# Re-timing of the beta/gamma row transpose and the token-column step within the QKV phase

A Trainium2 kernel in raw Bass, reviewed for correctness before it was run.

## The reference

~~~python
import math
import jax
import jax.numpy as jnp
from jax import lax
import numpy as np
D_MODEL = 2048
BATCH = 1
SEQ = 256
DEPTH = 1
DEC_BATCH = 8
DEC_SEQ = 8
PAST_LEN = 2048
PAGE_SIZE = 128
LRU_WIDTH = D_MODEL // 2
LRU_BLOCKS = 16
LRU_BLOCK = LRU_WIDTH // LRU_BLOCKS
LRU_C = 8.0
CONV_WIDTH = 4
DN_HEAD_DIM = 128
DN_HEADS = (D_MODEL // 2) // DN_HEAD_DIM
DN_DK = DN_HEAD_DIM
DN_DV = DN_HEAD_DIM
DN_QK = DN_HEADS * DN_DK
DN_VW = DN_HEADS * DN_DV
DN_CHUNK = 64
POOL_WIDTH = D_MODEL // 2
POOL_WINDOWS = (2, 4, 8, 16)
POOL_GROUPS = 4
POOL_GROUP = POOL_WIDTH // POOL_GROUPS
POOL_BUF = 15
D_FF = 4 * D_MODEL
EPS = 1e-6
IN_SPLITS = (LRU_WIDTH, LRU_WIDTH, DN_QK, DN_QK, DN_VW, DN_VW, DN_HEADS, DN_HEADS, POOL_WIDTH, D_MODEL, D_MODEL, D_MODEL)
D_IN = sum(IN_SPLITS)
kernel_name = 'hybrid_rglru_deltanet_pool_step'
def rmsnorm(x, gain):
    xf = x.astype(jnp.float32)
    y = xf * lax.rsqrt(jnp.mean(xf * xf, axis=-1, keepdims=True) + EPS)
    return (y * gain.astype(jnp.float32)).astype(x.dtype)
def split_cols(p):
    outs = []
    start = 0
    for w in IN_SPLITS:
        outs.append(p[..., start:start + w])
        start += w
    return outs
def causal_dwconv(x, buf, w, b=None):
    full = jnp.concatenate([buf.astype(x.dtype), x], axis=1)
    T = x.shape[1]
    y = sum(full[:, j:j + T] * w[j].astype(x.dtype) for j in range(CONV_WIDTH))
    if b is not None:
        y = y + b.astype(x.dtype)
    return y, full[:, T:]
def _lin_combine(c1, c2):
    a1, b1 = c1
    a2, b2 = c2
    return a1 * a2, a2 * b1 + b2
def rg_lru(x, w_a, b_a, w_x, b_x, lam, h0):
    B, T, _ = x.shape
    f32 = jnp.float32
    xf = x.astype(f32)
    xb = xf.reshape(B, T, LRU_BLOCKS, LRU_BLOCK)
    r = jax.nn.sigmoid(jnp.einsum('btnc,ncd->btnd', xb, w_a.astype(f32)).reshape(B, T, LRU_WIDTH) + b_a.astype(f32))
    i = jax.nn.sigmoid(jnp.einsum('btnc,ncd->btnd', xb, w_x.astype(f32)).reshape(B, T, LRU_WIDTH) + b_x.astype(f32))
    log_a = -LRU_C * r * jax.nn.softplus(-lam.astype(f32))
    a = jnp.exp(log_a)
    bterm = jnp.sqrt(-jnp.expm1(2.0 * log_a)) * (i * xf)
    bterm = bterm.at[:, 0].add(a[:, 0] * h0.astype(f32))
    _, h = lax.associative_scan(_lin_combine, (a, bterm), axis=1)
    return h, h[:, -1]
def l2norm(x):
    return x * lax.rsqrt(jnp.sum(x * x, axis=-1, keepdims=True) + EPS)
def gated_delta_rule(q, k, v, beta, g, s0):
    B, T, H, DK = q.shape
    DV = v.shape[-1]
    C = DN_CHUNK if T >= DN_CHUNK else T
    n = -(-T // C)
    pad = n * C - T
    def prep(a):
        a = jnp.pad(a, [(0, 0), (0, pad)] + [(0, 0)] * (a.ndim - 2))
        a = a.reshape((B, n, C) + a.shape[2:])
        return jnp.moveaxis(a, (1, 3), (0, 2))
    q, k, v, beta, g = prep(q), prep(k), prep(v), prep(beta), prep(g)
    gamma = jnp.cumsum(g, axis=-1)
    incl = jnp.tril(jnp.ones((C, C), dtype=bool))
    strict = jnp.tril(jnp.ones((C, C), dtype=bool), k=-1)
    decay = jnp.exp(jnp.where(incl, gamma[..., :, None] - gamma[..., None, :], -jnp.inf))
    kk = jnp.einsum('nbhik,nbhjk->nbhij', k, k)
    a_mat = jnp.eye(C, dtype=jnp.float32) + jnp.where(strict, beta[..., None] * decay * kk, 0.0)
    eg = jnp.exp(gamma)
    rhs = jnp.concatenate([beta[..., None] * v, (beta * eg)[..., None] * k], axis=-1)
    sol = lax.linalg.triangular_solve(a_mat, rhs, left_side=True, lower=True, unit_diagonal=True)
    u_c, wk_c = sol[..., :DV], sol[..., DV:]
    qk = jnp.einsum('nbhik,nbhjk->nbhij', q, k) * decay
    qg = q * eg[..., None]
    kd = k * jnp.exp(gamma[..., -1:] - gamma)[..., None]
    g_last = jnp.exp(gamma[..., -1])
    def step(s, inp):
        qg_c, kd_c, uc, wkc, qk_c, gl_c = inp
        w = uc - jnp.einsum('bhck,bhkv->bhcv', wkc, s)
        o = jnp.einsum('bhck,bhkv->bhcv', qg_c, s) + jnp.einsum('bhij,bhjv->bhiv', qk_c, w)
        s = gl_c[..., None, None] * s + jnp.einsum('bhck,bhcv->bhkv', kd_c, w)
        return s, o
    s_last, o = lax.scan(step, s0, (qg, kd, u_c, wk_c, qk, g_last))
    o = jnp.moveaxis(o, (0, 2), (1, 3)).reshape(B, n * C, H, DV)[:, :T]
    return o, s_last
def multiscale_pool(u, buf, past_len, w_pool, scale):
    B, T, _ = u.shape
    f32 = jnp.float32
    P = POOL_BUF
    full = jnp.concatenate([buf.astype(f32), u.astype(f32)], axis=1)
    cs = jnp.concatenate([jnp.zeros((B, 1, POOL_WIDTH), f32), jnp.cumsum(full, axis=1)], axis=1)
    pos = jnp.arange(T) + 1 + past_len
    means = []
    for gi, w in enumerate(POOL_WINDOWS):
        c0 = gi * POOL_GROUP
        c1 = c0 + POOL_GROUP
        s = cs[:, P + 1:P + 1 + T, c0:c1] - cs[:, P + 1 - w:P + 1 - w + T, c0:c1]
        cnt = jnp.minimum(pos, w).astype(f32)
        means.append(s / cnt[None, :, None])
    pooled = jnp.concatenate(means, axis=-1)
    d = (pooled - full[:, P:]).reshape(B, T, POOL_GROUPS, POOL_GROUP)
    y = jnp.einsum('btgc,gcd->btgd', d, w_pool.astype(f32)).reshape(B, T, POOL_WIDTH) * scale.astype(f32)
    return y.astype(u.dtype), full[:, T:].astype(u.dtype)
def layer(x, past_len, h0, lru_buf, s0, dn_buf, pool_buf,
          norm_mix, w_in, lru_conv_w, lru_conv_b, lru_gate_a_w, lru_gate_a_b, lru_gate_x_w, lru_gate_x_b,
          lru_lambda, dn_conv_w, dn_a_log, dn_dt_bias, dn_norm_w, pool_w, pool_scale,
          w_br_lru, w_br_dn, w_br_pool, w_out, norm_mlp, w_up, w_down):
    B, T, _ = x.shape
    f32 = jnp.float32
    xn = rmsnorm(x, norm_mix)
    xl, gl, q, k, v, z, b_raw, a_raw, u_pool, g_lru, g_dn, g_pool = split_cols(xn @ w_in)
    xl, new_lru_buf = causal_dwconv(xl, lru_buf, lru_conv_w, lru_conv_b)
    h, h_last = rg_lru(xl, lru_gate_a_w, lru_gate_a_b, lru_gate_x_w, lru_gate_x_b, lru_lambda, h0)
    o_lru = (h * jax.nn.gelu(gl.astype(f32))).astype(x.dtype)
    qkv, new_dn_buf = causal_dwconv(jnp.concatenate([q, k, v], axis=-1), dn_buf, dn_conv_w)
    qkv = jax.nn.silu(qkv.astype(f32))
    qh = l2norm(qkv[..., :DN_QK].reshape(B, T, DN_HEADS, DN_DK)) * (DN_DK ** -0.5)
    kh = l2norm(qkv[..., DN_QK:2 * DN_QK].reshape(B, T, DN_HEADS, DN_DK))
    vh = qkv[..., 2 * DN_QK:].reshape(B, T, DN_HEADS, DN_DV)
    beta = jax.nn.sigmoid(b_raw.astype(f32))
    g = -jnp.exp(dn_a_log.astype(f32)) * jax.nn.softplus(a_raw.astype(f32) + dn_dt_bias.astype(f32))
    o, s_last = gated_delta_rule(qh, kh, vh, beta, g, s0.astype(f32))
    o = o * lax.rsqrt(jnp.mean(o * o, axis=-1, keepdims=True) + EPS) * dn_norm_w.astype(f32)
    o = o * jax.nn.silu(z.astype(f32).reshape(B, T, DN_HEADS, DN_DV))
    o_dn = o.reshape(B, T, DN_VW).astype(x.dtype)
    o_pool, new_pool_buf = multiscale_pool(u_pool, pool_buf, past_len, pool_w, pool_scale)
    merged = (jax.nn.sigmoid(g_lru) * (o_lru @ w_br_lru)
              + jax.nn.sigmoid(g_dn) * (o_dn @ w_br_dn)
              + jax.nn.sigmoid(g_pool) * (o_pool @ w_br_pool))
    x = x + merged @ w_out
    hm = jnp.square(jax.nn.relu(rmsnorm(x, norm_mlp) @ w_up))
    x = x + hm @ w_down
    return x, (h_last, new_lru_buf, s_last, new_dn_buf, new_pool_buf)
def setup_inputs(seed: int = 0) -> dict:
    key = jax.random.key(seed)
    ks = iter(jax.random.split(key, 40))
    f32 = jnp.float32
    L = DEPTH
    dn_conv_ch = 2 * DN_QK + DN_VW
    def nrm(shape, scale):
        return jax.random.normal(next(ks), shape, f32) * scale
    x_prompt = nrm((BATCH, SEQ, D_MODEL), 1.0)
    x_sample = nrm((DEC_BATCH, DEC_SEQ, D_MODEL), 1.0)
    state_lru_h = nrm((L, DEC_BATCH, LRU_WIDTH), 0.5)
    state_lru_conv = nrm((L, DEC_BATCH, CONV_WIDTH - 1, LRU_WIDTH), 1.0)
    state_dn_s = nrm((L, DEC_BATCH, DN_HEADS, DN_DK, DN_DV), 0.05)
    state_dn_conv = nrm((L, DEC_BATCH, CONV_WIDTH - 1, dn_conv_ch), 1.0)
    state_pool = nrm((L, DEC_BATCH, POOL_BUF, POOL_WIDTH), 1.0)
    norm_mix = 1.0 + nrm((L, D_MODEL), 0.02)
    w_in = nrm((L, D_MODEL, D_IN), D_MODEL ** -0.5)
    lru_conv_w = nrm((L, CONV_WIDTH, LRU_WIDTH), CONV_WIDTH ** -0.5)
    lru_conv_b = nrm((L, LRU_WIDTH), 0.02)
    lru_gate_a_w = nrm((L, LRU_BLOCKS, LRU_BLOCK, LRU_BLOCK), LRU_BLOCK ** -0.5)
    lru_gate_a_b = nrm((L, LRU_WIDTH), 0.02)
    lru_gate_x_w = nrm((L, LRU_BLOCKS, LRU_BLOCK, LRU_BLOCK), LRU_BLOCK ** -0.5)
    lru_gate_x_b = nrm((L, LRU_WIDTH), 0.02)
    a0 = jax.random.uniform(next(ks), (L, LRU_WIDTH), f32, 0.9, 0.999)
    lru_lambda = jnp.log(a0) - jnp.log1p(-a0)
    dn_conv_w = nrm((L, CONV_WIDTH, dn_conv_ch), CONV_WIDTH ** -0.5)
    dn_a_log = jnp.log(jax.random.uniform(next(ks), (L, DN_HEADS), f32, 1.0, 16.0))
    dt = jnp.exp(jax.random.uniform(next(ks), (L, DN_HEADS), f32, math.log(1e-3), math.log(1e-1)))
    dn_dt_bias = dt + jnp.log(-jnp.expm1(-dt))
    dn_norm_w = 1.0 + nrm((L, DN_DV), 0.02)
    pool_w = nrm((L, POOL_GROUPS, POOL_GROUP, POOL_GROUP), POOL_GROUP ** -0.5)
    pool_scale = 1.0 + nrm((L, POOL_WIDTH), 0.02)
    w_br_lru = nrm((L, LRU_WIDTH, D_MODEL), LRU_WIDTH ** -0.5)
    w_br_dn = nrm((L, DN_VW, D_MODEL), DN_VW ** -0.5)
    w_br_pool = nrm((L, POOL_WIDTH, D_MODEL), POOL_WIDTH ** -0.5)
    w_out = nrm((L, D_MODEL, D_MODEL), D_MODEL ** -0.5)
    norm_mlp = 1.0 + nrm((L, D_MODEL), 0.02)
    w_up = nrm((L, D_MODEL, D_FF), D_MODEL ** -0.5)
    w_down = nrm((L, D_FF, D_MODEL), D_FF ** -0.5)
    norm_final = 1.0 + nrm((D_MODEL,), 0.02)
    return {'x_prompt': x_prompt, 'x_sample': x_sample,
            'state_lru_h': state_lru_h, 'state_lru_conv': state_lru_conv, 'state_dn_s': state_dn_s,
            'state_dn_conv': state_dn_conv, 'state_pool': state_pool,
            'norm_mix': norm_mix, 'w_in': w_in, 'lru_conv_w': lru_conv_w, 'lru_conv_b': lru_conv_b,
            'lru_gate_a_w': lru_gate_a_w, 'lru_gate_a_b': lru_gate_a_b, 'lru_gate_x_w': lru_gate_x_w,
            'lru_gate_x_b': lru_gate_x_b, 'lru_lambda': lru_lambda, 'dn_conv_w': dn_conv_w,
            'dn_a_log': dn_a_log, 'dn_dt_bias': dn_dt_bias, 'dn_norm_w': dn_norm_w, 'pool_w': pool_w,
            'pool_scale': pool_scale, 'w_br_lru': w_br_lru, 'w_br_dn': w_br_dn, 'w_br_pool': w_br_pool,
            'w_out': w_out, 'norm_mlp': norm_mlp, 'w_up': w_up, 'w_down': w_down, 'norm_final': norm_final}
def reference(x_prompt, x_sample, state_lru_h, state_lru_conv, state_dn_s, state_dn_conv, state_pool,
              norm_mix, w_in, lru_conv_w, lru_conv_b, lru_gate_a_w, lru_gate_a_b, lru_gate_x_w, lru_gate_x_b,
              lru_lambda, dn_conv_w, dn_a_log, dn_dt_bias, dn_norm_w, pool_w, pool_scale,
              w_br_lru, w_br_dn, w_br_pool, w_out, norm_mlp, w_up, w_down, norm_final):
    f32 = jnp.float32
    bp = x_prompt.shape[0]
    dt = x_prompt.dtype
    p_h0 = jnp.zeros((bp, LRU_WIDTH), f32)
    p_lru_buf = jnp.zeros((bp, CONV_WIDTH - 1, LRU_WIDTH), dt)
    p_s0 = jnp.zeros((bp, DN_HEADS, DN_DK, DN_DV), f32)
    p_dn_buf = jnp.zeros((bp, CONV_WIDTH - 1, 2 * DN_QK + DN_VW), dt)
    p_pool_buf = jnp.zeros((bp, POOL_BUF, POOL_WIDTH), dt)
    xp, xs = x_prompt, x_sample
    p_st, s_st = [], []
    for l in range(DEPTH):
        params = (norm_mix[l], w_in[l], lru_conv_w[l], lru_conv_b[l], lru_gate_a_w[l], lru_gate_a_b[l],
                  lru_gate_x_w[l], lru_gate_x_b[l], lru_lambda[l], dn_conv_w[l], dn_a_log[l], dn_dt_bias[l],
                  dn_norm_w[l], pool_w[l], pool_scale[l], w_br_lru[l], w_br_dn[l], w_br_pool[l], w_out[l],
                  norm_mlp[l], w_up[l], w_down[l])
        xp, st = layer(xp, 0, p_h0, p_lru_buf, p_s0, p_dn_buf, p_pool_buf, *params)
        p_st.append(st)
        xs, st = layer(xs, PAST_LEN, state_lru_h[l], state_lru_conv[l], state_dn_s[l], state_dn_conv[l],
                       state_pool[l], *params)
        s_st.append(st)
    y_prompt = rmsnorm(xp, norm_final)
    y_sample = rmsnorm(xs, norm_final)
    p_lru_h = jnp.stack([s[0] for s in p_st])
    p_lru_conv = jnp.stack([s[1] for s in p_st])
    p_dn_s = jnp.stack([s[2] for s in p_st])
    p_dn_conv = jnp.stack([s[3] for s in p_st])
    p_pool = jnp.stack([s[4] for s in p_st])
    s_lru_h = jnp.stack([s[0] for s in s_st])
    s_lru_conv = jnp.stack([s[1] for s in s_st])
    s_dn_s = jnp.stack([s[2] for s in s_st])
    s_dn_conv = jnp.stack([s[3] for s in s_st])
    s_pool = jnp.stack([s[4] for s in s_st])
    return (y_prompt, y_sample, p_lru_h, p_lru_conv, p_dn_s, p_dn_conv, p_pool,
            s_lru_h, s_lru_conv, s_dn_s, s_dn_conv, s_pool)
_drawn_inputs = setup_inputs
def setup_inputs(seed=0):
    import zlib
    import numpy as np
    out = dict(_drawn_inputs(seed))
    spreads = {}
    factors = {'lru_gate_a_b': 8.0,
     'lru_gate_x_b': 7.871,
     'dn_norm_w': 8.0,
     'pool_scale': 6.241,
     'norm_mlp': 3.462,
     'norm_final': 2.848}
    for name, (base, spread) in spreads.items():
        noise = np.random.default_rng([zlib.crc32(name.encode()), seed]).standard_normal(out[name].shape)
        drawn = base * np.exp(spread * noise) if base else spread * noise
        out[name] = jnp.asarray(drawn.astype(out[name].dtype))
    for name, factor in factors.items():
        out[name] = (out[name] * factor).astype(out[name].dtype)
    return out
~~~

## The kernel before

This version read memory that it had not written, or went out of bounds:

~~~text
RuntimeError: Attempt to read data for sbuf tensor token_columns_68 (id: 25) accessed memory that's uninitialized
~~~

Parts that the change does not touch are left out, as marked.

~~~python
from contextlib import ExitStack
import numpy as np
import concourse.bass as bass
from concourse import mybir
ALU = mybir.AluOpType
ACT = mybir.ActivationFunctionType
F32 = mybir.dt.float32
F32R = mybir.dt.float32r
P = 128
D = 2048
NP, DB, DT = 256, 8, 8
NS = DB * DT
N = NP + NS
W = D // 2
FF = 4 * D
KD, KW = D // P, W // P
HEADS = W // P
CW = 4
PB = 15
GROUPS, GW_ = 4, 256
EPS = 1e-6
XL0, GL0, Q0, BA0 = 0, W, 2 * W, 6 * W
# ... lines 23 to 25 left out
BACK = {"lru": D, "dn": D + W, "pool": D + 2 * W}
CT = 32
C_MIX, C_MLP, C_FIN, C_CW = 0, KD, 2 * KD, 3 * KD
C_CB = C_CW + CT * CW
C_GA, C_GX, C_LAM, C_PS = C_CB + KW, C_CB + 2 * KW, C_CB + 3 * KW, C_CB + 4 * KW
C_DNW = C_CB + 5 * KW
C_ALOG, C_DTB = C_DNW + 1, C_DNW + 2
NPAR = C_DNW + 3
RING, BANKS = 6, 4
TILE = 4 * 256
BA_N = 8
QKV_N, QKV_T = 2, 0
LRU_N, LRU_T = QKV_N + 6 * 8, QKV_T + 6 * 4
GPL_N, GPL_T = LRU_N + 4 * 8, LRU_T + 4 * 4
POOL_N, POOL_T = GPL_N + 4 * 12, GPL_T + 4 * 8
GPP_N, GPP_T = POOL_N + 16, POOL_T + 8
Z_N, Z_T = GPP_N + 4 * 12, GPP_T + 4 * 8
GPD_N, GPD_T = Z_N + 16, Z_T + 8
OUT_N, OUT_T = GPD_N + 4 * 12, GPD_T + 4 * 8
MLP_N, MLP_T = OUT_N + 4 * 8, OUT_T + 4 * 4
class Chain:
# ... lines 47 to 59 left out
    def leave(self, times, name):
        _, start, _, per = self.loop
        assert self.n - start == per, (name, self.n - start)
        self.n, self.loop = start + times * per, None
def cols(t, index, width, lo=0, n=None, rows=P):
    n = width if n is None else n
    if isinstance(index, int):
        return t[0:rows, index * width + lo:index * width + lo + n]
    return t[0:rows, bass.ds(index * width + lo, n)]
def build(nc, A):
    with ExitStack() as ctx:
# ... lines 71 to 76 left out
        RAW, HI = sb("raw", RING * TILE), sb("hi", RING * TILE, F32R)
        LO = nc.alloc_sbuf_tensor_at("lo", [P, RING * TILE], F32R, offset=at_raw)
        XH, XL = sb("x_hi", KD * N, F32R), sb("x_lo", KD * N, F32R)
        OH, OL = sb("o_hi", KW * N, F32R), sb("o_lo", KW * N, F32R)
        MG = sb("merged", KD * N)
        at_qkv = place[0]
        QKV = sb("qkv", 24 * N)
        SCR = sb("scratch", 24 * N)
        at_end = place[0]
        MH = nc.alloc_sbuf_tensor_at("merged_hi", [P, KD * N], F32R, offset=at_qkv + 4 * KD * N)
        ML = nc.alloc_sbuf_tensor_at("merged_lo", [P, KD * N], F32R, offset=at_qkv + 8 * KD * N)
# ... lines 88 to 90 left out
        PRM = sb("params", NPAR)
        R = sb("rms_scale", N)
        GS = sb("gate", 2 * N)
        RN, BG = sb("qk_scale_rows", N), sb("beta_gamma_rows", N)
        RS, SELS = sb("rows_split", 2 * N, F32R), sb("row_pickers", 2 * P, F32R)
        COL = sb("token_columns", 3 * 56)
        MASKI = sb("mask_incl", N)
        LM = sb("level_masks", 6 * P)
        M1T = sb("mask_first_t", P)
        ident, ones = sb("ident", P), sb("ones", P)
        EONE = sb("one_column", 32)
        ID2 = sb("ident_pairs", 8)
        SELW = sb("sample_tokens", P)
        BM = sb("batch_mask", DB)
        LH0, LHO = sb("lru_h0", KW * DB), sb("lru_h_out", KW * (DB + 1))
        NSP = sb("lru_rate", KW)
        RC = sb("pool_recip", GROUPS * 16)
        F16 = sb("pool_first", 32)
        SMALL = sb("small", 4)
        assert place[0] <= nc.sbuf_usable_end, place[0]
        def samples_of(t, lo):
            return t.rearrange("p (b x) -> p b x", b=DB)[:, :, lo:lo + DT]
        def scr(lo, n, rows=P):
            return SCR[0:rows, lo:lo + n]
        CI, CO, PAD = scr(0, CT * 24), scr(768, CT * 27), [scr(1632, 347), scr(1984, 347)]
        CV, TR, TI, TH, G2, GL, AA = (scr(2336 + 2 * N * i, 2 * N) for i in range(7))
        GWT = scr(2336 + 14 * N, 4 * P)
        SEG = scr(2336 + 14 * N + 4 * P, N, 16)
        ROW = [SCR[0:16, 2976 + N * i:2976 + N * (i + 1)] for i in (0, 1, 2, 3, 6, 7, 8, 9, 10, 11)]
        SQ8, SQA = MG[:, 0:8 * N], MG[:, 0:2 * N]
        GQ = (G2, G2, G2, MG[:, 14 * N:16 * N])
        HR = nc.alloc_sbuf_tensor_at("head_rows", [P, 2 * N], F32R, offset=at_qkv + 4 * 24 * N)
        RM = [HR[:, 0:N], HR[:, N:2 * N]]
        WX = scr(2 * N, 4 * P, NS)
        VT, XX, YY = scr(2 * N, N), scr(3 * N, N), scr(4 * N, N)
# ... lines 126 to 130 left out
        VB, KBG, KDC = scr(o, 3 * P), scr(o + 3 * P, 3 * P), scr(o + 6 * P, 3 * P)
        W0, U12, S1, WS = scr(o + 9 * P, P), scr(o + 10 * P, 2 * P), scr(o + 12 * P, P), scr(o + 13 * P, P)
        SS = scr(o + 14 * P, DB * P)
        assert o + 22 * P == 24 * N
        UP = scr(0, 910)
        SA, SB_ = scr(910, 910), scr(1820, 910)
        DD = scr(2730, 2 * N)
        PW = scr(3370, GROUPS * 2 * GW_)
        PI, PO = scr(5418, KW * DB * PB), scr(6378, KW * (DB + 1) * PB)
        ZT, O1 = scr(0, 2 * N), scr(2 * N, 2 * N)
        RO = scr(4 * N, N, 16)
        ZR = nc.alloc_sbuf_tensor_at("z_rows", [P, 2 * N], F32R, offset=at_qkv + 4 * 29 * N)
        ZRM = [ZR[:, 0:N], ZR[:, N:2 * N]]
        OSQ = scr(7 * N, 8 * N)
        OV, OT = scr(7 * N, N, 16), scr(8 * N, N, 16)
        RT = [scr(15 * N, N), scr(16 * N, N)]
        HF = scr(0, 2 * N)
        T0, T1, T2 = RT[0], RT[1], scr(17 * N, N)
        SQB, TOK = QKV[:, 16 * N:18 * N], scr(18 * N, 5 * 4)
        tokens = ((P, 0), (P, P), (NS, 2 * P))
        MB = [ctx.enter_context(nc.psum_tensor(f"main{i}", [P, 512], F32)) for i in range(4)]
        AX = [ctx.enter_context(nc.psum_tensor(f"aux{i}", [P, 512], F32)) for i in range(4)]
        def sem(name):
            return ctx.enter_context(nc.semaphore(name))
# ... lines 155 to 195 left out
        def _(sp):
# ... lines 197 to 199 left out
            def load(n0, per, it, j, w, row, col):
                n = n0 + it * per + j
                slot = n % RING
                if n >= RING:
                    sp.wait_ge(tile_used, n + 1)
                rows = w[row:row + 512] if isinstance(row, int) else w[bass.ds(row, 512)]
                src = rows[:, col:col + 256] if isinstance(col, int) else rows[:, bass.ds(col, 256)]
                sp.dma_start(RAW[:, slot * TILE:(slot + 1) * TILE].rearrange("p (b c) -> p b c", b=4),
                             src.rearrange("(b p) c -> p b c", p=P)).then_inc(raw_full[slot], 16)
            def first(j):
                load(0, 8, 0, j, A["w_in"], j // 2 * 512, Q0 + j % 2 * 256)
            def qkv(it):
                for j in range(8):
                    load(QKV_N, 8, it, j, A["w_in"], j % 4 * 512, it * 512 + (Q0 + j // 4 * 256))
# ... lines 214 to 240 left out
            for it in range(1, 6):
                qkv(it)
            for it in range(0, 4):
                lru(it)
# ... lines 245 to 269 left out
        def _(pool):
# ... lines 271 to 390 left out
            pool.dma_start(A["conv_out"], CO).then_inc(out_stored, 16)
            def rows(h):
                if h:
                    pool.wait_ge(bc_psum, h)
# ... lines 395 to 398 left out
            def head(h, following):
# ... lines 400 to 408 left out
                if following:
                    rows(h + 1).then_inc(rm_ready, 1)
                pool.wait_ge(dn_done, h + 1)
                pool.dma_start(A["s_out"][:, h].rearrange("b k v -> k b v"),
# ... lines 413 to 418 left out
                for t in (VB, KBG):
                    pool.memset(t[NS:P, 2 * P:3 * P], 0.0)
                ch.link(pool.memset(U12[NS:P, P:2 * P], 0.0))
            def clear_decay():
                ch.link(pool.memset(DTM, 0.0))
                pool.sem_inc(rm_ready, 1)
            def half(h0):
                ch.link(pool.memset(WQS, 0.0))
                clear_rows()
                for h in range(h0, h0 + 3):
                    head(h, True)
                head(h0 + 3, False)
            pool.wait_ge(row_beg, 2)
            rows(0)
            pool.wait_ge(h_ready, 4)
            clear_decay()
            pool.wait_ge(lho_copied, 4)
            pool.dma_start(A["lru_out"], LHO[:]).then_inc(out_stored, 16)
            pool.wait_ge(out_stored, 32)
            pool.wait_ge(o_ready, 4)
            half(0)
            pool.dma_start(PI, A["pool_in"]).then_inc(pool_loaded, 16)
            pool.dma_start(PW, A["pool_w"]).then_inc(pool_loaded, 16)
            ups = UP.rearrange("p (m c) -> p m c", m=2)
            ch.link(pool.memset(ups[:, :, 0:PB], 0.0))
            pool.wait_ge(pool_loaded, 32)
            samples = [ups[:, m, PB + NP:455].rearrange("p (b t) -> p b t", b=DB) for m in range(2)]
            for g in range(GROUPS):
                if g:
                    pool.wait_ge(d_ready, g)
                    pool.wait_ge(ptail_copied, g)
                for m in range(2):
                    c = 2 * g + m
                    ins = pool.tensor_copy(samples[m][:, :, 0:PB],
                                           PI[:, c * 120:(c + 1) * 120].rearrange("p (b t) -> p b t", b=DB))
                ins.then_inc(pfx_ready, 1)
                pool.wait_ge(pfx_ready, g + 1)
                pool.wait_ge(evacuated, POOL_T + 2 * g + 2 + BANKS)
                for m in range(2):
                    c = 2 * g + m
                    pool.tensor_copy(PO[:, c * 135:c * 135 + PB], ups[:, m, NP:NP + PB])
                    ins = pool.tensor_copy(
                        PO[:, c * 135 + PB:(c + 1) * 135].rearrange("p (b t) -> p b t", b=DB),
                        samples[m][:, :, DT:DT + PB])
                ins.then_inc(ptail_copied, 1)
            pool.wait_ge(ptail_copied, GROUPS)
            pool.dma_start(A["pool_out"], PO).then_inc(out_stored, 16)
            pool.wait_ge(out_stored, 48)
            pool.wait_ge(o_ready, 8)
            rows(4)
            clear_decay()
            half(4)
            pool.wait_ge(ro_ready, 1)
            for s in range(4):
                if s:
                    pool.wait_ge(zb_psum, s)
                for m in range(2):
                    h = 2 * s + m
                    ins = pool.tensor_scalar(ZRM[m], RS[:, 0:N].bitcast(F32), ID2[:, h:h + 1], None, ALU.mult)
                ins.then_inc(zm_ready, 1)
            pool.wait_ge(o_ready, 12)
            pool.dma_start(X2, A["x"]).then_inc(x2_loaded, 16)
            pool.wait_ge(mlo_ready, 8)
            for n in (*range(1, 8), *range(9, 15)):
                pool.wait_ge(sq2_ready, n)
                if n > 1:
                    pool.wait_ge(sq2_used, n - 1)
                acc = SQA if n < 8 else SQB
                if n in (1, 9):
                    pool.tensor_copy(acc, GS[:]).then_inc(sq2_used, 1)
                else:
                    pool.tensor_tensor(acc, acc, GS[:], ALU.add).then_inc(sq2_used, 1)
        def joined(a, b):
            return {i: [*a.get(i, ()), *b.get(i, ())] for i in {*a, *b}}
        def walk(split, n0, per, it, tiles, after):
            for j in range(tiles):
                split(n0, per, it, j)
                for step in after.get(j + 1, ()):
                    step()
        def walk_ahead(split, n0, per, it, tiles, after):
            split(n0, per, it, 0)
            for j in range(tiles):
                if j + 1 < tiles:
                    split(n0, per, it, j + 1)
                for step in after.get(j + 1, ()):
                    step()
        def lru_steps(step, it):
            return {pos: [lambda k=k: step(it, k) for k in ks]
                    for pos, ks in ((3, (0,)), (4, (1,)), (5, (2, 3)), (6, (4,)), (7, (5, 6, 7)))}
        def qkv_steps(rms, silu, rows):
            steps = {0: [rms], 1: [lambda: silu(0)], 4: [lambda: silu(1)]}
            for s in range(2, 11):
                steps[4 * s - 1] = [lambda s=s: silu(s)]
            for i, part in enumerate((0, 1, 6, 2, 4, 5)):
                steps[10 + 4 * i] = [lambda part=part: rows(part)]
            steps[38] = [lambda: rows(3)]
            return steps
        def down_tile(d):
            return 16 + d // 2 * 4 + 2 + d % 2
        def dn_place(k, peeled):
            if peeled:
                after = (0, 6, 11, 14, 17, 21, 24, 28, 30, 33, 35, 38, 40, 43, 45, 48, 51, 54, 59)[k]
                return 5 + after // 8, after % 8
            if k < 6:
                return ((1, 7), (2, 5), (3, 7), (4, 2), (4, 5), (4, 7))[k]
            return (5 + (k - 6) // 2, (3, 7)[k % 2]) if k < 18 else (11, 6)
        def dn_steps(step, h, late):
            steps = {}
            for k in range(19):
                pos = dn_place(k, False)[0] + 4
                if (pos > 12) == late:
                    steps.setdefault(pos - 12 * late, []).append(lambda k=k: step(h, k))
            return steps
        @block.scalar
        def _(act):
            ch = Chain(act, act_step)
            act.dma_start(PRM[:], A["params"]).then_inc(const_loaded, 16)
            act.dma_start(LH0[:], A["lru_h0"]).then_inc(const_loaded, 16)
            def split(n0, per, it, j):
                n = n0 + it * per + j
                slot, use = n % RING, n // RING
                act.wait_ge(raw_full[slot], 16 * (use + 1))
                act.wait_ge(tile_used, n + 1)
                act.activation(HI[:, slot * TILE:(slot + 1) * TILE], RAW[:, slot * TILE:(slot + 1) * TILE],
                               ACT.Copy).then_inc(hi_ready, 1)
            def root(n, rows=P):
                act.wait_ge(var_ready, n)
                act.activation(*n_root[n - 1], ACT.Sqrt).then_inc(sqrt_ready, 1)
            n_root = [(T1, T0), (ROW[5], ROW[4]), (OT, OV), (T1, T0)]
            act.wait_ge(ones_ready, 1)
            act.activation(GS[:, 0:1], ones[:, 0:1], ACT.Square)
            for g in range(4):
                split(0, 8, 0, 2 * g)
                if g == 0:
                    act.wait_ge(const_loaded, 32)
                for k in range(4 * g, 4 * g + 4):
                    if k % 2 == 0:
                        act.wait_ge(x_loaded[k // 2], 16)
                    act.activation(XH[:, k * N:(k + 1) * N], MG[:, k * N:(k + 1) * N], ACT.Copy,
                                   scale=PRM[:, C_MIX + k:C_MIX + k + 1]).then_inc(xhi_ready, 1)
                split(0, 8, 0, 2 * g + 1)
                for i in (2 * g, 2 * g + 1):
                    act.activation(QKV[:, 2 * i * N:2 * (i + 1) * N], MG[:, 2 * i * N:2 * (i + 1) * N],
                                   ACT.Square).then_inc(sqx_ready, 1)
            def silu(strip):
                act.wait_ge(conv_ready, strip + 1)
                act.activation(TH, CV, ACT.Tanh).then_inc(th_ready, 1)
            def row_scalars(part):
                if part == 1:
                    act.wait_ge(row_c, 1)
                    act.activation(ROW[6], ROW[4], ACT.Ln)
                    act.activation(F16[:, 24:32], F16[:, 16:24], ACT.Ln).then_inc(row_d, 1)
                    return
                if part in (4, 5, 6):
                    return
                if part == 2:
                    act.wait_ge(row_e, 1)
                    act.activation(ROW[8], ROW[7], ACT.Exp, scale=-1.0).then_inc(row_f, 1)
                    return
                if part == 3:
                    act.wait_ge(row_cols, 1)
                    for c, n in enumerate((P, P, NS)):
                        ins = act.activation(COL[0:n, c * 56 + 48:c * 56 + 56], COL[0:n, c * 56 + 8:c * 56 + 16],
                                             ACT.Exp)
                    ins.then_inc(row_beg, 1)
                    return
                act.wait_ge(row_a, 1)
                act.activation(ROW[2], ROW[0], ACT.Tanh, scale=0.5)
                act.activation(ROW[3], ROW[1], ACT.Exp).then_inc(row_b, 1)
                act.activation(NSP[:], F16[:, 8:16], ACT.Exp)
                act.activation(SMALL[:, 3:4], PRM[:, C_ALOG:C_ALOG + 1], ACT.Exp).then_inc(row_b, 1)
            def qk_squares(i):
                if i == 0:
                    act.wait_ge(qkv_ready, 8)
                    act.wait_ge(xlo_ready, KD)
                for r in range(4 * i, 4 * i + 4):
                    if r >= 8:
                        act.wait_ge(sq_used, 1 + r - 7)
                    act.activation(SQ8[:, r % 8 * N:(r % 8 + 1) * N], QKV[:, r * N:(r + 1) * N],
                                   ACT.Square).then_inc(qk_sq, 1)
            for j in range(2):
                split(BA_N, 2, 0, j)
            steps = qkv_steps(lambda: root(1), silu, row_scalars)
            for i, n in enumerate((28, 29, 30, 32)):
                steps.setdefault(n, []).append(lambda i=i: qk_squares(i))
            steps[37] = [lambda: root(2)]
            split(QKV_N, 8, 1, 0)
            for n in range(40):
                if n == 0:
                    act.activation(GS[:, 0:1], ones[:, 0:1], ACT.Sqrt)
                    steps[n][0]()
                if n + 1 < 40:
                    split(QKV_N, 8, 1 + (n + 1) // 8, (n + 1) % 8)
                for step in steps.get(n, ()) if n else ():
                    step()
            def lru_step(it, k):
# ... lines 615 to 766 left out
        def _(dve):
# ... lines 768 to 853 left out
            def silu(strip):
# ... lines 855 to 860 left out
                stt(cols(QKV, strip, 2 * N), TH, 1.0, CV, ALU.add, ALU.mult).then_inc(qkv_ready, 1)
            def rows_split(i, rows):
                c = slice(i * N, (i + 1) * N)
                link(dve.tensor_copy(RS[0:16, c], rows[0:16, :]))
                link(tt(RS[32:48, c], rows[0:16, :], RS[0:16, c].bitcast(F32), ALU.subtract))
            def row_scalars(part):
                z, nz, u, d, ln, sp_ = ROW[9], ROW[1], ROW[4], ROW[5], ROW[6], ROW[7]
# ... lines 868 to 931 left out
            for j in range(2):
                split(BA_N, 2, 0, j)
            steps = qkv_steps(rms_first, silu, row_scalars)
            steps[37] = [row_norms]
            for n in range(40):
                split(QKV_N, 8, 1 + n // 8, n % 8)
                for step in steps.get(n, ()):
                    step()
            def lru_conv(it):
# ... lines 941 to 1102 left out
            def late(it, n0, t0, g0, h0, branch):
                gate1, merge1 = lambda: gate(n0, t0, it, 1), lambda: merge(n0, t0, g0, it, 1, branch)
                dn = [lambda k=k: dn_step(h0, k) for k in range(19)]
                if h0 is not None and it == 0:
                    return {1: [dn[7], dn[8]], 2: [dn[9], dn[10], dn[11]], 3: [dn[12], gate1, dn[13], dn[14]],
                            4: [dn[16]], 5: [dn[17], merge1, dn[18]]}
                steps = {2: [gate1], 4: [merge1]}
                return steps if h0 is None else joined(steps, dn_steps(dn_step, it + h0, True))
            gated(0, GPL_N, GPL_T, 0, 0, 0, {4: [lambda k=k: lru_step(3, k) for k in (3, 0, 4, 1, 5, 2, 6)],
                                            5: [lambda: lru_step(3, 7)]})
# ... lines 1113 to 1143 left out
            def pool_out(g):
# ... lines 1145 to 1151 left out
                tt(OL[:, c], DD, OH[:, c].bitcast(F32), ALU.subtract).then_inc(o_ready, 1)
            steps = late(3, GPL_N, GPL_T, 0, 0, 0)
            steps[8] = [lambda: pool_sums(0)]
            for g in (1, 2):
                steps[8 + 4 * g] = [lambda g=g: pool_out(g - 1), lambda g=g: pool_sums(g)]
            walk(split, POOL_N, 16, 0, 16, steps)
            gated(0, GPP_N, GPP_T, 8, 4, 1, {4: [lambda: pool_out(2), lambda: pool_sums(3)], 6: [lambda: pool_out(3)]})
            for it in range(1, 4):
# ... lines 1160 to 1166 left out
            def z_out(s):
# ... lines 1168 to 1180 left out
                tt(OL[:, c], O1, OH[:, c].bitcast(F32), ALU.subtract).then_inc(o_ready, 1)
            steps = late(3, GPP_N, GPP_T, 8, 4, 1)
            steps[6] = [o_norm]
            for s in range(3):
                steps[8 + 4 * s] = [lambda s=s: z_out(s)]
            walk(split, Z_N, 16, 0, 16, steps)
            dve.wait_ge(ss_stored, HEADS * 32)
            gated(0, GPD_N, GPD_T, 16, None, 2, {4: [lambda: z_out(3)]})
# ... lines 1189 to 1260 left out
            for k in range(KD):
                c = slice(k * N, (k + 1) * N)
                if k < 12:
                    ins = tt(MG[:, c], MG[:, c], AX[3][:, 0:N], ALU.mult)
                else:
                    ins = stt(MG[:, c], X2[:, c], PRM[:, C_FIN + k:C_FIN + k + 1], AX[3][:, 0:N], ALU.mult, ALU.mult)
                ins.then_inc(out_ready, 1)
        @block.tensor
        def _(pe):
            pe.sem_inc(tile_used, RING)
            def product(bank, hi, lo, xh, xl, first, last):
                pe.matmul(bank, hi, xh, start=first, stop=False)
                pe.matmul(bank, hi, xl, start=False, stop=False)
                return pe.matmul(bank, lo, xh, start=False, stop=last)
            def tile(n0, per, t0, tper, it, j, t, kb, blocks, xh, xl, wait=None, between=(), half=None):
                slot = (n0 + it * per + j) % RING
                pe.wait_ge(lo_ready, it * per + (n0 + j + 1 + RING))
                if wait is not None:
                    pe.wait_ge(*wait)
                for m in range(2):
                    if kb == 0:
                        pe.wait_ge(evacuated, it * tper + (t0 + t + m + 1))
                    for k in range(4):
                        at = slot * TILE + k * 256 + m * P
                        x = slice((kb + k) * N, (kb + k + 1) * N)
                        ins = product(MB[(t + m) % 4][:, 0:N], HI[:, at:at + P], LO[:, at:at + P],
                                      xh[:, x], xl[:, x], kb + k == 0, kb + k == blocks - 1)
                        for b, step in between:
                            if b == 4 * m + k and b < 7:
                                step()
                    if half is not None and m == 0:
                        ins.then_inc(half, 1)
                ins.then_inc(tile_used, 1)
                for b, step in between:
                    if b == 7:
                        step()
            def first_tile(j):
                g, s = j // 2, j % 2
                pe.wait_ge(lo_ready, j + 1 + RING)
                for k in range(4 * g, 4 * g + 4):
                    pe.wait_ge(xlo_ready, k + 1)
                    x = slice(k * N, (k + 1) * N)
                    for m in range(2):
                        at = j % RING * TILE + k % 4 * 256 + m * P
                        ins = product(MB[2 * s + m][:, 0:N], HI[:, at:at + P], LO[:, at:at + P], XH[:, x], XL[:, x],
                                      k == 0, k == KD - 1)
                ins.then_inc(tile_used, 1)
            def x_sum():
                pe.wait_ge(sqx_sum, 1)
                pe.wait_ge(ones_ready, 1)
                pe.matmul(AX[0][:, 0:N], ones[:], QKV[:, 0:N], start=True, stop=True).then_inc(sq_used, 1)
            def beta_a(j):
                slot = (BA_N + j) % RING
                pe.wait_ge(lo_ready, BA_N + j + 1 + RING)
                for k in range(8 * j, 8 * j + 8):
                    x = slice(k * N, (k + 1) * N)
                    at = slot * TILE + k % 8 * P
                    ins = product(AX[3][:, 0:N], HI[:, at:at + P], LO[:, at:at + P], XH[:, x], XL[:, x],
                                  k == 0, k == KD - 1)
                ins.then_inc(tile_used, 1)
            pe.wait_ge(ones_ready, 1)
            for i in range(16):
                pe.matmul(AX[1][:, 0:P], ones[:], ones[:], start=True, stop=True)
            for j in range(7):
                first_tile(j)
            x_sum()
            first_tile(7)
            for j in range(2):
                beta_a(j)
            def strip(n0, per, t0, tper, it, j, t, xh, xl, waits=None, tiles=4, between=None):
                for i in range(tiles):
                    tile(n0, per, t0, tper, it, j + i, t, 4 * i, 4 * tiles, xh, xl,
                         None if waits is None else waits(i), (between or {}).get(j + i, ()))
            def turn_rows():
                pe.wait_ge(row_g, 1)
                for c, (n, lo, hi) in enumerate(((P, 0, P), (P, P, 2 * P), (NS, NP, N))):
                    for i, row in enumerate((ROW[9], ROW[2], ROW[8])):
                        ins = pe.transpose(AX[0][0:n, c * 48 + i * 16:c * 48 + (i + 1) * 16], row[:, lo:hi],
                                           ident[0:16, 0:16])
                ins.then_inc(row_psum, 1)
            def qkv(it, between):
                for s in range(2):
                    strip(QKV_N, 8, QKV_T, 4, it, 4 * s, 2 * s, XH, XL, between=between)
            def qk_sums(i):
                if i == 0:
                    pe.wait_ge(qkv_ready, 8)
                    pe.wait_ge(masks_ready, 1)
                pe.wait_ge(qk_sq, 4 * i + 4)
                for j in range(4):
                    r = 4 * i + j
                    ins = pe.matmul(AX[1][32 * j:32 * j + 16, 0:N], EONE[:, 15 - r:31 - r],
                                    SQ8[:, r % 8 * N:(r % 8 + 1) * N], start=i == 0, stop=i == 3)
                ins.then_inc(sq_used, 4)
            for it in range(1, 4):
                qkv(it, {})
            qkv(4, {5: [(7, lambda: qk_sums(0))], 6: [(7, lambda: qk_sums(1))], 7: [(7, lambda: qk_sums(2))]})
            qkv(5, {1: [(7, lambda: qk_sums(3))], 2: [(7, turn_rows)]})
            def gates(it):
                pe.wait_ge(gw_loaded, it * 16 + 16)
                pe.wait_ge(conv_ready, it + 13)
                if isinstance(it, int) and it == 0:
                    pe.wait_ge(row_beg, 2)
                for m in range(2):
                    for g in range(2):
                        ins = pe.matmul(AX[2 * m + g][:, 0:N], GWT[:, (2 * m + g) * P:(2 * m + g + 1) * P],
                                        CV[:, m * N:(m + 1) * N], start=True, stop=True)
                ins.then_inc(gates_psum, 1)
            def lru(it, between):
                strip(LRU_N, 8, LRU_T, 4, it, 0, 0, XH, XL, between=between)
                strip(LRU_N, 8, LRU_T, 4, it, 4, 2, XH, XL, between=between)
            for it in range(4):
                lru(it, {7: [(7, lambda: gates(it))]})
            units = ((P, 0, P), (P, P, 2 * P), (NS, NP, N))
            def dn_step(h, k, first):
                def mm(out, a, b):
                    return pe.matmul(out, a, b, start=True, stop=True)
                if k == 0:
                    pe.wait_ge(rm_ready, h + 1)
                    if first:
                        pe.wait_ge(o_ready, first)
                    if not (isinstance(h, int) and h == 0):
                        pe.wait_ge(dn_done, h)
                    lo, hi = SELS[:, 0:P], SELS[:, P:2 * P]
                    mm(AX[2][:, 0:N], hi, RM[1])
                    mm(AX[0][:, 0:N], hi, RM[0])
                    mm(AX[1][:, 0:N], lo, RM[0])
                    mm(AX[3][:, 0:N], lo, RM[1]).then_inc(bc_psum, 1)
                elif k == 1:
                    pe.wait_ge(khat_ready, h + 1)
                    pe.wait_ge(vt_ready, h + 1)
                    for n, lo, hi in units:
                        mm(AX[0][0:n, lo:hi], KT[:, lo:hi], KB[:, lo:hi])
                        mm(AX[1][0:n, lo:hi], KT[:, lo:hi], QT[:, lo:hi])
                    for c, (n, lo, hi) in enumerate(units):
                        pe.transpose(AX[2][0:n, c * P:(c + 1) * P], VT[:, lo:hi], ident[:])
                        ins = pe.transpose(AX[3][0:n, c * P:(c + 1) * P], KT[:, lo:hi], ident[:])
                    ins.then_inc(tok_psum, 1)
                elif k == 2:
                    pe.wait_ge(lt_ready, h + 1)
                    for n, lo, hi in units[0:2]:
                        pe.transpose(AX[0][:, lo:hi], XT[:, lo:hi], ident[:])
                    mm(AX[0][0:NS, NP:N], XT[:, NP:N], ident[:, 0:NS]).then_inc(xt_psum, 1)
                elif k < 15 and k % 2:
                    level = (k - 3) // 2
                    pe.wait_ge(x_ready, h * 7 + (level + 1))
                    for n, lo, hi in units[:3 if level < 2 else 2]:
                        ins = mm(AX[1][0:n, lo:hi], LT[:, lo:hi], XX[:, lo:hi])
                    ins.then_inc(y_psum, 1)
                elif k < 15:
                    level = (k - 4) // 2
                    pe.wait_ge(y_ready, h * 6 + (level + 1))
                    if level == 0:
                        pe.wait_ge(tok_scaled, h + 1)
                    for n, lo, hi in units[:3 if level < 2 else 2]:
                        if level < 5:
                            mm(AX[2][0:n, lo:hi], XT[:, lo:hi], YY[:, lo:hi])
                        ins = mm(AX[3][0:n, lo:hi], YY[:, lo:hi], XT[:, lo:hi])
                    ins.then_inc(z_psum, 1)
                elif k == 15:
                    pe.wait_ge(x_ready, h * 7 + 7)
                    for c, (n, lo, hi) in enumerate(units):
                        mm(AX[0][0:n, c * P:(c + 1) * P], XT[:, lo:hi], VB[:, c * P:(c + 1) * P])
                    for c in (1, 2):
                        n, lo, hi = units[c]
                        ins = mm(AX[1][:, lo:hi], KBG[:, c * P:(c + 1) * P], XT[:, lo:hi])
                    ins.then_inc(uw_psum, 1)
                elif k == 16:
                    pe.wait_ge(w0_ready, h + 1)
                    pe.wait_ge(qg_ready, h + 1)
                    pe.wait_ge(ss_loaded, h * 16 + 16)
                    mm(AX[3][:, 0:P], W0, QKD[:, 0:P])
                    for r in range(2):
                        for j in range(4):
                            b = 2 * j + r
                            pe.matmul(AX[2][32 * j:32 * (j + 1), 2 * P:3 * P], WQS[:, 32 * b - 16 * r:32 * b - 16 * r + 32],
                                      SS[:, b * P:(b + 1) * P], start=r == 0, stop=r == 1)
                    mm(AX[2][:, 0:P], KDC[:, 0:P], W0).then_inc(s1_psum, 1)
                elif k == 17:
                    pe.wait_ge(s1_ready, h + 1)
                    pe.wait_ge(ws_ready, h + 1)
                    mm(AX[1][:, P:2 * P], WK1, S1)
                    mm(AX[1][:, 2 * P:3 * P], SELW[:], WS).then_inc(w1_psum, 1)
                elif k == 18:
                    pe.wait_ge(w_ready, h + 1)
                    pe.matmul(AX[3][:, P:2 * P], S1, QG1, start=True, stop=False)
                    pe.matmul(AX[3][:, P:2 * P], U12[:, 0:P], QKD[:, P:2 * P], start=False, stop=True)
                    pe.matmul(AX[3][:, NP:N], U12[:, P:2 * P], QKD[:, NP:N], start=True, stop=False)
                    pe.matmul(AX[3][:, NP:N], WS, ident.rearrange("p (b x) -> p b x", b=DB)[:, :, DT:2 * DT],
                              start=False, stop=True)
                    mm(AX[2][:, 0:P], KDC[:, P:2 * P], U12[:, 0:P])
                    for i in range(2):
                        ins = mm(AX[i][:, 0:512], KDC[32 * i:32 * (i + 1), 2 * P:3 * P], WX[32 * i:32 * (i + 1), :])
# ... lines 1453 to 1549 left out
LINKS = {"lru": 8, "gpl": 4, "gpp": 6, "rglru": 1}
def kernel(x_prompt, x_sample, state_lru_h, state_lru_conv, state_dn_s, state_dn_conv, state_pool,
# ... lines 1552 to 1583 left out
    A = {k: nc.dram_tensor("in_" + k, t.shape, F32, kind="ExternalInput").ap() for k, t in inputs.items()}
    A.update({k: nc.dram_tensor("out_" + k, s, F32, kind="ExternalOutput").ap() for k, s in outputs.items()})
    build(nc, A)
    r = run_bass_kernel_spmd(nc, [{"in_" + k: t for k, t in inputs.items()}], core_ids=[0]).results[0]
    rows = lambda k, n: r["out_" + k].reshape(P, -1, n).transpose(2, 1, 0).reshape(n, -1)
    y, conv, lru, pooled = rows("y", N), rows("conv_out", 27), rows("lru_out", 9), rows("pool_out", 135)
    return (y[:NP].reshape(1, NP, D), y[NP:].reshape(DB, DT, D),
            lru[0:1].reshape(1, 1, W), conv[0:3, 3 * W:].reshape(1, 1, 3, W),
# ... lines 1592 to 1597 left out
~~~

## The change

The change brings the token-column table `COL` into existence earlier in the QKV phase. On TensorE the transposes of the beta and gamma rows (`turn_rows`) move from the third tile of the last QKV pass to the fifth tile of the pass before it. On ScalarE and VectorE the step that fills `COL` and takes its exponential (`rows(3)`) moves from tile step 38 to step 34. The columns then exist before the row-norm step at 37, while the six-slot weight ring keeps flowing.

~~~diff
--- before.py
+++ after.py
@@ -510,9 +510,9 @@
             for s in range(2, 11):
                 steps[4 * s - 1] = [lambda s=s: silu(s)]
             for i, part in enumerate((0, 1, 6, 2, 4, 5)):
                 steps[10 + 4 * i] = [lambda part=part: rows(part)]
-            steps[38] = [lambda: rows(3)]
+            steps[34] = [lambda: rows(3)]
             return steps
         def down_tile(d):
             return 16 + d // 2 * 4 + 2 + d % 2
         def dn_place(k, peeled):
@@ -1352,10 +1352,10 @@
                                     SQ8[:, r % 8 * N:(r % 8 + 1) * N], start=i == 0, stop=i == 3)
                 ins.then_inc(sq_used, 4)
             for it in range(1, 4):
                 qkv(it, {})
-            qkv(4, {5: [(7, lambda: qk_sums(0))], 6: [(7, lambda: qk_sums(1))], 7: [(7, lambda: qk_sums(2))]})
-            qkv(5, {1: [(7, lambda: qk_sums(3))], 2: [(7, turn_rows)]})
+            qkv(4, {4: [(7, turn_rows)], 5: [(7, lambda: qk_sums(0))], 6: [(7, lambda: qk_sums(1))], 7: [(7, lambda: qk_sums(2))]})
+            qkv(5, {1: [(7, lambda: qk_sums(3))]})
             def gates(it):
                 pe.wait_ge(gw_loaded, it * 16 + 16)
                 pe.wait_ge(conv_ready, it + 13)
                 if isinstance(it, int) and it == 0:
~~~

## The check

The check is the build for the chip, then a run in the instruction-level simulator with its race detector on. The run must end, and the outputs must be finite and agree with the reference within bounds. The ways it can end:

A. it passes
B. a data race: two accesses to the same memory (SBUF, PSUM or DRAM) that nothing orders, a PSUM bank conflict among them
C. a semaphore race: a wait that different increments can meet, or an increment or clear that is not ordered with a wait and can change what the wait sees
D. deadlock or hang: instructions wait on each other for ever, whether the build finds the cycle, the simulator stops, or the run times out
E. NaN or inf turns up in an output or on the way
F. wrong values: finite, but they differ from the reference by more than the check allows
G. a read of memory that was never written or still holds another tile's data, or an access out of bounds
H. the build refuses the kernel: no space, an operand or instruction that the hardware rules do not allow, or a check of the builder such as low-precision accumulation
I. the chip stops the program with an error

## The review, before the run

**What moves.** With n counting tiles from pass 1, `turn_rows` goes from after n=34 to after n=28 (`4: [(7, turn_rows)]` in pass 4). `rows(3)` goes from 38 to 34. On VectorE and ScalarE it now precedes silu(9) at 35 and `row_norms` / `root(2)` at 37. The old failure is a read of `COL` before it was written. The new order removes that. The body of `row_norms` is not shown.

**Deadlock.**
- TensorE stops after tile 28 on `pe.wait_ge(row_g, 1)`. `tile_used` for tile 28 is raised before the step runs, because `b == 7` steps follow `ins.then_inc(tile_used, 1)`.
- With `RING` = 6, loads and splits can reach n=34. VectorE can therefore run parts 4 and 5 at n=26 and n=30, the latest places that could raise `row_g`.
- VectorE up to n=30 needs tile 30's high half, which ScalarE splits at the head of its n=29 turn.
- ScalarE first blocks on TensorE at n=30. `qk_squares(2)` needs `sq_used` up to 5: 1 from `x_sum` plus 4 from `qk_sums(0)` after tile 29. TensorE gets there once `row_g` arrives.
- `qk_squares(3)` at 32 needs 9, which `qk_sums(1)` after tile 30 supplies.
- Before step 34 ScalarE runs `split(35)`, which needs tile 29 used. VectorE has already split through 34, so TensorE can supply it. `rows(3)` waits on `row_psum` from tile 28 and closes no cycle, even if VectorE also waits there for ScalarE's `row_beg`.

**PSUM.** `turn_rows` writes `AX[0]` columns 0 to 143. The earlier content is `x_sum`, which VectorE reads at step 0, ahead of `row_g`. `qk_sums` uses `AX[1]`, and the open strip accumulates in `MB[2]` and `MB[3]`. By the Trainium skill's page "PSUM — Partial Sum Buffer", accumulation bits are cleared within a bank, so these groups do not disturb each other. `gates(0)` reuses `AX[0]` to `AX[3]` after `row_beg` 2 and `conv_ready` 13. The latter is raised by VectorE after `row_norms`, so `AX[1]` stays protected wherever the second `row_beg` increment sits.

**`RS` and `RM`.** Pool's `rows(0)` waits `row_beg` 2. If VectorE raises it inside part 3, it no longer implies `row_norms`. However, Pool first issues the `conv_out` store, whose tails should depend on the LRU convolutions, later in VectorE order. That should still order the `RS` write, though the hidden Pool lines have to confirm it.

**`ROW` buffers.** The transposes read `ROW[9]`, `ROW[2]` and `ROW[8]`. `row_g` must already cover them, and it is unchanged. `row_norms` now follows VectorE's wait for the transposes, which is safer for any scratch reuse.

**Least trusted place.** `turn_rows` reads `ident[0:16, 0:16]` but waits only for `row_g`. It used to follow `qk_sums(0)`, which has `pe.wait_ge(masks_ready, 1)`. Now it precedes that wait, and TensorE's only earlier direct wait for a constant is `ones_ready`. If `masks_ready` is what publishes `ident`, the order must come through VectorE. That would be a wait on Pool for the `SEG` row mask, the clearing of `RS`, or the convolution prefixes, made before `row_g`. Such a dependency is very likely by n=30, but its lines are hidden. Without it the race detector would object, although `ident` would long since hold its value.

**Counts and numerics.** `row_psum`, `row_cols` and `row_beg` keep their totals. `sq_used` still ends at 17. Each `qk_sums` call and `turn_rows` runs once. Arithmetic and shapes are unchanged, and the ScalarE exponential reads `COL[0:n, ...]` only on valid rows.

A 60%, B 18%, C 2%, D 6%, E 1%, F 4%, G 7%, H 1%, I 1%.
Forecast: A

## The result

The version failed with a data race.

~~~text
RaceCondition: Single-core race (core 0)
WRITE(scratch_58) without proper synchronization with prior op READ(scratch_58) that updates out_stored to 16, but this WRITE only waited on out_stored >= 0. The prior op is SDMA packets on SWDGE queue 0 (qPoolDynamic) engines 0,1,2,3,4,5,6,7,8,9,10,11,12,13,14,15 (#5 on engine 0).
Prior Instruction I-1473 :  PL DMACopy wait:S[tail_copied]>=16 out=[dt.float32@out_conv_out_set:[[864, 128], [1, 864]]] in=[dt.float32@scratch_58_set+768:[[7680, 128], [1, 864]]] queue=qPoolDynamic mode=Copy oob_is_err=True cce_op=AluOpType.bypass single_packet=False ant_dge_precooked=False  update:S[out_stored]+=16
Current Instruction I-2185 : ACT Activation out=[dt.float32@scratch_58_set+640:[[7680, 128], [1, 320]]] in=[dt.float32@qkv_57_set+5120:[[7680, 128], [1, 320]], 0, 1, 0] func=ActivationFunctionType.Copy  update:S[dn_v_copied]++1
~~~

## The repair

A later version passed the same check. Against the failing version:

~~~diff
--- before.py
+++ after.py
@@ -425,22 +425,22 @@
             def half(h0):
                 ch.link(pool.memset(WQS, 0.0))
                 clear_rows()
                 for h in range(h0, h0 + 3):
                     head(h, True)
                 head(h0 + 3, False)
             pool.wait_ge(row_beg, 2)
             rows(0)
             pool.wait_ge(h_ready, 4)
+            pool.wait_ge(out_stored, 16)
             clear_decay()
             pool.wait_ge(lho_copied, 4)
             pool.dma_start(A["lru_out"], LHO[:]).then_inc(out_stored, 16)
-            pool.wait_ge(out_stored, 32)
             pool.wait_ge(o_ready, 4)
             half(0)
             pool.dma_start(PI, A["pool_in"]).then_inc(pool_loaded, 16)
             pool.dma_start(PW, A["pool_w"]).then_inc(pool_loaded, 16)
             ups = UP.rearrange("p (m c) -> p m c", m=2)
             ch.link(pool.memset(ups[:, :, 0:PB], 0.0))
             pool.wait_ge(pool_loaded, 32)
             samples = [ups[:, m, PB + NP:455].rearrange("p (b t) -> p b t", b=DB) for m in range(2)]
             for g in range(GROUPS):
~~~

## Which parts matter

Each of these was run through the same check:

- only the part of the repair at lines 434 to 434 (from `clear_decay()`) of the failing version: passed the check
- only the part of the repair at lines 437 to 437 (from `pool.wait_ge(out_stored, 32)`) of the failing version: failed with a data race, as before

## Why

**The two accesses.** The tool names Pool's store `pool.dma_start(A["conv_out"], CO).then_inc(out_stored, 16)` as the reader. `CO` is `scr(768, CT*27)`, so the store reads scratch columns 768 to 1631.

The writer is a ScalarE copy into columns 640 to 959, which raises `dn_v_copied`. With `N` = 320 that range is `VT = scr(2 * N, N)`. Its source starts at 5120 = 16·320 in `QKV`, the first V block, so this is head 0's V. The two ranges share columns 768 to 959.

**Why nothing orders them.** The store is known to have finished once `out_stored` has risen by its full count, and the only waits shown on `out_stored` are Pool's own. Pool's program order after the store is:

1. `pool.wait_ge(row_beg, 2)`, then `rows(0)`.
2. `pool.wait_ge(h_ready, 4)`, then `clear_decay()`, which ends in `pool.sem_inc(rm_ready, 1)`.
3. `pool.wait_ge(lho_copied, 4)` and the `lru_out` store.
4. `pool.wait_ge(out_stored, 32)`.

TensorE starts head 0 on `pe.wait_ge(rm_ready, h + 1)` with h = 0. The increment in step 2 meets that wait, so DeltaNet can begin before Pool has asked whether `conv_out` is stored. Hence the message that the write "only waited on out_stored >= 0". The wait in step 4 is a correct count (16 + 16) in the wrong place, because it stands after the release it should guard.

`XX` (960 to 1279) and `YY` (1280 to 1599) also lie inside `CO`. The tool stopped at `VT` and reported nothing for them.

**What the tested change had to do with it.** The diff does not touch these lines. It moves `turn_rows` and `rows(3)` in the QKV phase. The earlier version stopped on the uninitialised `token_columns` read, and this one stopped on the scratch race. The likely reading is that the race was there already and the earlier error hid it. No run shows the old schedule past that error, so this is not settled.

**The repair.** It inserts `pool.wait_ge(out_stored, 16)` before `clear_decay()`. At that point the only increment issued to `out_stored` is that of `conv_out`. Later waits of 32 and 48 match one more store each, and the tool says the store "updates out_stored to 16". A value of 16 therefore means exactly that `CO` has been read. The `rm_ready` increment then carries that fact to TensorE and onward.

The run with this insertion alone passed, so it is the whole cure. It orders the DMA before the release and does not merely silence the checker.

The run with only the deletion of `pool.wait_ge(out_stored, 32)` failed as before, so the deletion has no part in the cure. The full repair passed without that wait. `lru_out` reads `LHO`, which has its own allocation outside the scratch, and Pool still waits for 48 later.

**Not settled.** The ScalarE lines that write `VT` are left out, so the exact path from `rm_ready` to that copy is inferred. The insertion passing shows that the copy follows something Pool does from `clear_decay()` on. The failure shows that it does not follow the wait for 32.

## On a chip

It could do harm on a chip: the Trainium skill's page "DMA: Bandwidth & Descriptors" says that only the full semaphore count shows that a DMA has finished, so a slow store could send head 0's V out in the first 192 columns of `CO`. Whether the store really lasts that long behind `pool.wait_ge(h_ready, 4)` is not shown by any run.

## The review in hindsight

The review gave the data race 18%, but its least trusted place was another one, the read of `ident`. The full repair and the insertion alone both passed with that read unchanged, so the suspicion was empty.

No run showed its ordering of `RS` to be wrong, but the place where it passed the fault by is "However, Pool first issues the `conv_out` store, whose tails should depend on the LRU convolutions". The review used the store only as a point in Pool's order. It never asked when the store's own read of `CO` ends or who writes those columns next.

The printed lines gave enough for the suspicion: `CO` at 768 to 1631, `VT` at 640 to 959, `XX` and `YY` behind it, and `pool.sem_inc(rm_ready, 1)` standing before `pool.wait_ge(out_stored, 32)`. The ScalarE copy itself was left out and could not be read.

The review also kept to what the diff moved. The earlier run had ended in an error, so it was no evidence for code that came after that error.

The trace of the ring and the waits for deadlock stood up: the repaired version, with the same order in the QKV phase, ran to the end and passed.

## What to carry to other kernels

When a change removes an error that stopped the run, treat everything after that point as untested, including lines the change leaves alone. For each DMA that reads from a shared scratch area, list the views that overlap its columns, and find the semaphore that lets the next phase write them. Check that the wait on the DMA's completion comes before the increment of that semaphore, or that the writer waits for the DMA itself; the same wait a few lines later on the releasing engine does not guard a write that the increment has already released.
